# A change to a kernel

A Trainium2 kernel in raw Bass. Each change is traced through the code before it is run; then its result is given, and at the end why.

## The inputs

From the reference program:

~~~python
D_MODEL = 1024
BATCH = 1
SEQ = 128
DEPTH = 2
DEC_BATCH = 1
DEC_SEQ = 128
PAST_LEN = 128
GRID_W = 64
HEAD_DIM = 64
W_GROUP = D_MODEL // 4
H_GDN = W_GROUP // HEAD_DIM
H_RET = W_GROUP // HEAD_DIM
H_NAT = W_GROUP // HEAD_DIM
SC_WIDTH = W_GROUP
GDN_CONV = 3
SC_CONV = 3
CHUNK = 64
WIN_ROWS = 8
WIN_COLS = 16
QBLOCK = 128
ROPE_BASE = 10000.0
N_GROUPS = 4
EXPERTS_PER_GROUP = 8
N_EXPERTS = N_GROUPS * EXPERTS_PER_GROUP
TOP_K = 2
EXPERT_FF = 256
EPS = 1e-6
IN_SIZES = (3 * W_GROUP, W_GROUP, 2 * H_GDN, 2 * H_GDN, 3 * W_GROUP, W_GROUP, 3 * W_GROUP, 3 * SC_WIDTH)
IN_WIDTH = 3 * W_GROUP + W_GROUP + 4 * H_GDN + 4 * W_GROUP + 3 * W_GROUP + 3 * SC_WIDTH
kernel_name = 'hybrid_diffusion_parallel_heads_step'
~~~

The reference program's inputs, by name, type and shape:

~~~text
x_prompt: float32 [1, 128, 1024]
x_sample: float32 [1, 128, 1024]
state_gdn: float32 [1, 2, 2, 4, 64, 64]
state_ret: float32 [1, 2, 2, 4, 64, 64]
cache_nat_k: float32 [1, 2, 128, 4, 64]
cache_nat_v: float32 [1, 2, 128, 4, 64]
c: float32 [1, 1024]
c_ctx: float32 [1024]
ada_w: float32 [2, 1024, 6144]
ada_b: float32 [2, 6144]
norm_mix_w: float32 [2, 1024]
norm_ffn_w: float32 [2, 1024]
w_in: float32 [2, 1024, 3600]
gdn_conv_w: float32 [2, 3, 768]
gdn_a_log: float32 [2, 2, 4]
gdn_dt_bias: float32 [2, 2, 4]
gdn_norm_w: float32 [2, 64]
ret_gamma_logit: float32 [2, 2, 4]
nat_q_norm_w: float32 [2, 64]
nat_k_norm_w: float32 [2, 64]
nat_rpb: float32 [2, 4, 15, 31]
sc_conv_w: float32 [2, 3, 256]
w_out: float32 [2, 1024, 1024]
router_group_w: float32 [2, 1024, 4]
router_group_b: float32 [2, 4]
router_expert_w: float32 [2, 1024, 32]
router_expert_b: float32 [2, 32]
moe_w_gate: float32 [2, 32, 1024, 256]
moe_w_up: float32 [2, 32, 1024, 256]
moe_w_down: float32 [2, 32, 256, 1024]
~~~

## The kernel

This version passes the check below. Parts that the changes do not touch are left out, as marked.

~~~python
import math
from contextlib import ExitStack
import numpy as np
import concourse.bass as bass
from concourse import mybir
F32 = mybir.dt.float32
I32 = mybir.dt.int32
F32R = mybir.dt.float32r
ACT = mybir.ActivationFunctionType
ALU = mybir.AluOpType
AX = mybir.AxisListType
P = 128
D_MODEL, DEPTH = 1024, 2
KT = D_MODEL // P
NS = 2
TOK = NS * P
HEADS, HD = 4, 64
GRID_W, WIN_ROWS, WIN_COLS = 64, 8, 16
N_GROUPS, PER_GROUP, FF = 4, 8, 256
N_EXPERTS = N_GROUPS * PER_GROUP
QUAD, CAP = 4, 32
QUADS = N_EXPERTS // QUAD
GATE, UP, DOWN, DOWN_LAST = 0, 1, 3, 2
PIECES = 3
PIECE_LANDINGS = {GATE: QUADS, UP: QUADS, DOWN: QUADS, DOWN_LAST: 1}
PIECE_W = QUAD * 2048
ROUTER = N_GROUPS + N_EXPERTS
EPS = 1e-6
BIG = 1e30
QK_SCALE = HD ** -0.5
LEVELS = 7
RING, SLOT = 4, 6144
ADA_SLOTS, IN_SLOTS, OUT_SLOTS = 8, 5, 3
HEAD_SLOTS = ADA_SLOTS + IN_SLOTS + OUT_SLOTS
ADA_TILES = 6
ADA_FIRST = 3
ADA_UNITS = ADA_TILES * KT
def ada_piece(s, level):
    own = ADA_FIRST + (2 if s == 0 else 4)
    if level < 0:
        return own, 0, 2 * ADA_UNITS // 3
    if level == 0:
        return own, 2 * ADA_UNITS // 3, ADA_UNITS // 3
    if s == 0:
        return ADA_FIRST + 3, (level - 1) * (ADA_UNITS // 6), ADA_UNITS // 6
    return None, 0, 0
def inverse_count(s, level, g, transposed, lowest):
    per_group = 4 * (LEVELS - 1 - lowest) + 2
    if level == LEVELS - 1:
        return s * per_group + per_group - 1 + g
    return s * per_group + 4 * (level - lowest) + 2 * g + 1 + transposed
def slot_base(l, j):
    return l * (16 * HEAD_SLOTS // RING + 16 * PIECE_LANDINGS[j])
def head_landed(l, n):
    return slot_base(l, n % RING) + 16 * (n // RING + 1)
def piece_landed(l, q, i):
    turns = 1 if i == DOWN_LAST else q + 1
    return slot_base(l, i) + 16 * HEAD_SLOTS // RING + 16 * turns
def ada_load(i):
    return i if i < ADA_FIRST else i + IN_SLOTS
def in_load(i):
    return ADA_FIRST + i
def out_load(i):
    return ADA_SLOTS + IN_SLOTS + i
TOKCOLS = 16 + 2 * HEADS * HD
OUT_TILES = (4, 2, 2)
assert HEAD_SLOTS % RING == 0 and QUAD * CAP == P and QUAD * SLOT == RING * SLOT
def layout(*parts):
    at, out = 0, {}
    for name, width in parts:
        out[name] = slice(at, at + width)
        at += width
    return out, at
CONST, CONST_W = layout(
    ("ident", P), ("zeros", P), ("ones", P), ("blockones", P), ("upto_f", P), ("upto_b", P),
    ("after_f", P), ("after_b", P), ("rot", P), ("cos", P), ("sin", P), ("lag_f", P), ("lag_b", P),
    ("cross_f", P), ("cross_b", P), ("colmask", GRID_W), ("fold", 2 * ADA_TILES), ("idx", 2), ("prio", PER_GROUP),
    ("levels", 2 * LEVELS * P))
PARAM, PARAM_W = layout(
# ... lines 80 to 83 left out
ARENA, ARENA_W = layout(
# ... lines 85 to 87 left out
GROUP_W = 8 * 512
PER = dict(
# ... lines 90 to 106 left out
def build_trunk(nc, src, dst):
    with ExitStack() as ctx:
        def sb(name, *shape):
            return ctx.enter_context(nc.sbuf_tensor(name, list(shape), F32))
        def two_types(name, *shape):
            with nc.sbuf_tensor(name, list(shape), F32) as plain:
                pass
            rounded = ctx.enter_context(nc.sbuf_tensor(name + "_r", list(shape), F32R))
            return plain, rounded
        with nc.sbuf_tensor("ring_all", [P, RING * SLOT], F32) as ring_all:
# ... lines 117 to 119 left out
        hT, hT_r = two_types("hT", P, KT, TOK)
        const = sb("const", P, CONST_W)
        param, param_r = two_types("param", P, PARAM_W)
        arena, arena_r = two_types("arena", P, ARENA_W)
# ... lines 124 to 147 left out
        most = ctx.enter_context(nc.sbuf_tensor("most", [P, 1], I32))
        ps = ctx.enter_context(nc.psum_tensor("ps", [P, 8, 512], F32))
        sem = {name: ctx.enter_context(nc.semaphore(name)) for name in PER}
        slot_in = [ctx.enter_context(nc.semaphore(f"slot_in{j}")) for j in range(RING)]
        const_in = ctx.enter_context(nc.semaphore("const_in"))
        cond_in = ctx.enter_context(nc.semaphore("cond_in"))
        cond_zero = ctx.enter_context(nc.semaphore("cond_zero"))
        cond_e = ctx.enter_context(nc.semaphore("cond_silu"))
        state_out = ctx.enter_context(nc.semaphore("state_out"))
        kv_out = ctx.enter_context(nc.semaphore("kv_out"))
        y_out = ctx.enter_context(nc.semaphore("y_out"))
        gen = {name: ctx.enter_context(nc.semaphore("gen_" + name))
               for name in ("go", "in", "gu", "silu", "act", "tr", "t")}
        chain_dve = ctx.enter_context(nc.semaphore("chain_dve"))
        chain_act = ctx.enter_context(nc.semaphore("chain_act"))
        def C(name):
            return const[:, CONST[name]]
        def Q(name):
            return param[:, PARAM[name]]
        def A(name):
            return arena[:, ARENA[name]]
        def bc(ap, *shape):
            return ap.broadcast_to([P, *shape])
# ... lines 171 to 184 left out
        levels = C("levels").rearrange("p (d b c) -> p d b c", d=2, b=LEVELS)
        ident = C("ident")
        g0 = ARENA["natqk"].start
        def group(g, part):
            at = g0 + g * GROUP_W + part * 512
            return arena[:, at:at + 512].rearrange("p (h c) -> p h c", h=HEADS)
# ... lines 191 to 195 left out
        MOE, MOE_W = layout(
# ... lines 197 to 200 left out
        def M(name):
            return arena[:, MOE[name]]
# ... lines 203 to 214 left out
        def gate_rows(w, e, k):
            return piece[w][:, e, k * FF:(k + 1) * FF]
        def down_rows(kk, e, half):
            return piece[2][:, e, kk * D_MODEL + half * 512:kk * D_MODEL + (half + 1) * 512]
# ... lines 219 to 227 left out
        after = [C("after_f"), C("after_b")]
# ... lines 229 to 232 left out
        def bank(b, width=512):
            return ps[:, b, 0:width]
        def heads(ap):
            return ap.rearrange("p (h c) -> p h c", h=HEADS)
        def unit_slot(v):
            return 1 + v // 3, slice(v % 3 * 2 * P, (v % 3 + 1) * 2 * P)
        def tiles768(ap, cols):
            return ap.rearrange("p (k n) -> p k n", k=KT)[:, :, cols]
        def proj_bank(u):
            return (u + 2) % 8
        block = ctx.enter_context(nc.Block())
        def rise(layer, name, n):
            return layer * PER[name] + n
        class Links:
            def __init__(self):
                self.count = 0
            def next(self):
                self.count += 1
                return self.count
            def restart(self):
                self.count = 0
        @block.sync
        def _(sp):
            sp.dma_start(condT, src["condT"]).then_inc(cond_in, 16)
            def ring_in(n, what):
                rows, width = what
                sp.dma_start(ring[n % RING][:, 0:width], rows).then_inc(slot_in[n % RING], 16)
# ... lines 260 to 267 left out
            def head_slot(l, i):
                name, part, width, _, _ = loads[i]
                if name == "w_tok":
                    return src[name][l], width
                if name == "w_out":
                    return src[name][l][:, part:part + width], width
                return src[name][l, part], width
            def slot_free(l, i):
                if i < HEAD_SLOTS:
                    _, _, _, name, n = loads[i]
                    sp.wait_ge(sem[name], rise(l, name, n))
                else:
                    sp.wait_ge(sem["piece_mm"], rise(l, "piece_mm", i - HEAD_SLOTS + 1))
            def piece_in(i, four, landed):
                sp.dma_start(piece[i], four[:, :, i * 2048:(i + 1) * 2048].rearrange("e p r -> p e r")).then_inc(slot_in[landed], 16)
            def down_half_in(kk, four, landed):
                half = slice(kk * D_MODEL, (kk + 1) * D_MODEL)
                sp.dma_start(piece[2][:, :, half], four[:, :, 4096:SLOT][:, :, half].rearrange("e p r -> p e r")).then_inc(slot_in[landed], 16)
            for l in range(DEPTH):
                for i in range(HEAD_SLOTS):
# ... lines 288 to 292 left out
                    if l == 0 and i == 0:
                        sp.dma_start(xT[:], src["xT"]).then_inc(const_in, 16)
                        sp.dma_start(const[:], src["const"]).then_inc(const_in, 16)
                    if i == RING - 1:
                        if l > 0:
# ... lines 298 to 316 left out
        def _(pe):
            mm = nc.tensor.matmul
            def in_slot(l, i):
                pe.wait_ge(slot_in[i % RING], head_landed(l, i))
            with pe.Fori(0, DEPTH) as l:
                pe.wait_ge(cond_e, 1)
                pe.wait_ge(sem["layer_done"], rise(l, "layer_done", 1))
                def ada(i, bank_in, units=range(ADA_UNITS)):
                    if units[0] == 0:
                        in_slot(l, ada_load(i))
                    slot = ring[ada_load(i) % RING][:]
                    for u in units:
                        m, k = divmod(u, KT)
                        lead = 2 * (ADA_TILES - 1 - m)
                        j = 32 * (k % 4)
                        last = mm(ps[j:j + 32, bank_in, 0:P], condp[:, k, lead:lead + 32], slot[:, k * 768 + m * P:k * 768 + (m + 1) * P],
                                  start=u < 4, stop=u >= ADA_UNITS - 4, tile_position=(0, j), skip_group_check=True)
                    if units[-1] == ADA_UNITS - 1:
                        last.then_inc(sem["ada_mm"], 1)
                def ada_transpose(i, bank_out):
                    pe.wait_ge(const_in, 32)
                    pe.wait_ge(sem["ada_row"], rise(l, "ada_row", i + 1))
                    mm(ps[:, bank_out, 0:2 * ADA_TILES], adarow[:], C("fold"),
                       start=True, stop=True).then_inc(sem["ada_tr"], 1)
                def norm_sum(squares, part, bank_in, tiles):
                    pe.wait_ge(sem["norm_sq"], rise(l, "norm_sq", part))
                    for k in tiles:
                        last = mm(bank(bank_in, TOK), C("ones"), squares[:, k * TOK:(k + 1) * TOK], start=k == 0, stop=k == KT - 1)
                    if tiles[-1] == KT - 1:
                        last.then_inc(sem["norm_mm"], 1)
                for i in range(ADA_FIRST):
                    if i >= 2:
                        pe.wait_ge(sem["ada_row"], rise(l, "ada_row", i - 1))
                    ada(i, 6 + i % 2)
                    if i == 0:
                        norm_sum(norm, 1, 1, range(KT))
                    if i > 0:
                        if i > 1:
                            pe.wait_ge(sem["ada_dve"], rise(l, "ada_dve", i - 1))
                        ada_transpose(i - 1, 5)
                pe.wait_ge(sem["ada_dve"], rise(l, "ada_dve", ADA_FIRST - 1))
                ada_transpose(ADA_FIRST - 1, 5)
                pe.wait_ge(sem["h_act"], rise(l, "h_act", 1))
                pe.wait_ge(sem["h_dve"], rise(l, "h_dve", 1))
                slot = ring[in_load(0) % RING][:]
                in_slot(l, in_load(0))
                for s in range(NS):
                    for k in range(KT):
                        last = mm(bank(proj_bank(s)), hT[:, k, s * P:(s + 1) * P],
                                  slot[:, k * TOKCOLS + 16:(k + 1) * TOKCOLS], start=k == 0, stop=k == KT - 1)
                    last.then_inc(sem["proj_mm"], 1)
                for s in range(NS):
                    for k in range(KT):
                        last = mm(ps[:, proj_bank(2), 16 * s:16 * s + 16], hT[:, k, s * P:(s + 1) * P],
                                  slot[:, k * TOKCOLS:k * TOKCOLS + 16], start=k == 0, stop=k == KT - 1)
                last.then_inc(sem["proj_mm"], 1)
                free_of = {8: ("proj_dve", 1), 9: ("proj_dve", 2), 10: ("proj_dve", 3), 11: ("proj_act", 1),
                           12: ("proj_act", 2), 13: ("proj_act", 3), 14: ("proj_act", 4)}
                pe.wait_ge(sem["h_lo"], rise(l, "h_lo", 1))
                for v in range(12):
                    u = v + 3
                    if u in free_of:
                        name, n = free_of[u]
                        pe.wait_ge(sem[name], rise(l, name, n))
                    pe.wait_ge(sem["p_lo"], rise(l, "p_lo", v + 1))
                    i, cols = unit_slot(v)
                    low = tiles768(ring_r[in_load(i) % RING][:], cols)
                    for m in range(2):
                        out, tile = ps[:, proj_bank(u), m * TOK:(m + 1) * TOK], slice(m * P, (m + 1) * P)
                        for k in range(KT):
                            hi = pw_hi[v % 2][:, k, tile]
                            mm(out, hi, ph_hi[:, k, :], start=k == 0, stop=False)
                            mm(out, hi, h_lo[:, k, :], start=False, stop=False)
                            last = mm(out, low[:, k, tile], ph_hi[:, k, :], start=False, stop=k == KT - 1)
                    last.then_inc(sem["proj_mm"], 1)
                pe.wait_ge(sem["proj_act"], rise(l, "proj_act", 10))
                pe.wait_ge(sem["proj_dve"], rise(l, "proj_dve", 5))
                pe.wait_ge(sem["qk_sq"], rise(l, "qk_sq", 1))
                for b in range(4):
                    last = mm(bank(b), C("blockones"), norm[:, b * 512:(b + 1) * 512], start=True, stop=True)
                last.then_inc(sem["qk_mm"], 1)
                mm(bank(4), C("rot"), retqk[:, :, P:TOK], start=True, stop=True).then_inc(sem["rope_mm"], 1)
                ada(ADA_FIRST, 7)
                ada_transpose(ADA_FIRST, 6)
                pe.wait_ge(sem["pad_act"], rise(l, "pad_act", 1))
                pe.wait_ge(sem["pad_pool"], rise(l, "pad_pool", 1))
                pe.wait_ge(sem["qk_dve"], rise(l, "qk_dve", 1))
                for s in range(NS):
                    for j in range(2):
                        last = mm(ps[:, s, j * 256:(j + 1) * 256], natqk[:, j, s * P:(s + 1) * P],
                                  npad[:, j, s].rearrange("p i c -> p (i c)"), start=True, stop=True)
                for j in range(2):
                    last = mm(ps[:, 2, j * 256:(j + 1) * 256], natqk[:, j, P:TOK],
                              Q("ck")[:, j * 256:(j + 1) * 256], start=True, stop=True)
                last.then_inc(sem["nat_mm"], 1)
                pe.wait_ge(sem["rpad_act"], rise(l, "rpad_act", 1))
                pe.wait_ge(sem["rpad_pool"], rise(l, "rpad_pool", 1))
                pe.wait_ge(sem["ada_dve"], rise(l, "ada_dve", ADA_FIRST + 1))
                for s in range(NS):
                    for j in range(2):
                        last = mm(ps[:, 6 + s, j * 256:(j + 1) * 256], retqk[:, 2 + j, s * P:(s + 1) * P],
                                  rpad[:, j, s].rearrange("p i c -> p (i c)"), start=True, stop=True)
                last.then_inc(sem["ret_mm"], 1)
                for j in range(2):
                    last = nc.tensor.transpose(ps[:, 5, j * P:(j + 1) * P], retqk[:, 2 + j, 0:P], ident)
                last.then_inc(sem["ret_kt"], 1)
                ada(ADA_FIRST + 1, 3)
                pe.wait_ge(sem["nat_p"], rise(l, "nat_p", 1))
                for b in range(3):
                    for h in range(HEADS):
                        last = nc.tensor.transpose(ps[:, b, h * P:(h + 1) * P],
                                                   nat_s[:, (b * HEADS + h) * P:(b * HEADS + h + 1) * P], ident)
                last.then_inc(sem["nat_tr"], 1)
                ada_transpose(ADA_FIRST + 1, 4)
                pe.wait_ge(sem["nat_pt"], rise(l, "nat_pt", 1))
                for j in range(2):
                    for s in range(NS):
                        parts = [(vp[:, s, 1, j, i * P:(i + 1) * P], nat_t[:, (s * HEADS + 2 * j + i) * P:(s * HEADS + 2 * j + i + 1) * P])
                                 for i in range(2)]
                        if s == 1:
                            parts += [(cv[:, 2 * j + i, :], nat_t[:, (2 * HEADS + 2 * j + i) * P:(2 * HEADS + 2 * j + i + 1) * P])
                                      for i in range(2)]
                        for n, (v, p) in enumerate(parts):
                            last = mm(ps[:, 3, j * 256 + s * P:j * 256 + (s + 1) * P], v, p,
                                      start=n == 0, stop=n == len(parts) - 1)
                last.then_inc(sem["nat_o"], 1)
                pe.wait_ge(sem["ret_a"], rise(l, "ret_a", 1))
                pe.wait_ge(sem["ada_dve"], rise(l, "ada_dve", ADA_FIRST + 2))
                for j in range(2):
                    for s in range(NS):
                        parts = [(vp[:, s, 0, j, i * P:(i + 1) * P], ret_a[:, s, 2 * j + i, :]) for i in range(2)]
                        if s == 1:
                            parts += [(s_ret[:, d, j, :], qx[:, d, j, :]) for d in range(2)]
                        for n, (v, p) in enumerate(parts):
                            last = mm(ps[:, 4, j * 256 + s * P:j * 256 + (s + 1) * P], v, p,
                                      start=n == 0, stop=n == len(parts) - 1)
                last.then_inc(sem["ret_o"], 1)
                pe.wait_ge(sem["ret_kd"], rise(l, "ret_kd", 1))
                for d in range(2):
                    for j in range(2):
                        last = mm(ps[:, d, j * 256:(j + 1) * 256], ret_kd[:, d, j * P:(j + 1) * P],
                                  vp[:, 0, 0, j, :], start=True, stop=True)
                last.then_inc(sem["ret_sf"], 1)
                pe.wait_ge(sem["ret_og"], rise(l, "ret_og", 1))
                mm(bank(2), C("blockones"), ef.rearrange("p h c -> p (h c)"), start=True, stop=True).then_inc(sem["ret_mean"], 1)
                pe.wait_ge(sem["ret_sq"], rise(l, "ret_sq", 1))
                pe.wait_ge(sem["nat_out"], rise(l, "nat_out", 1))
                mm(bank(3), C("blockones"), eb.rearrange("p h c -> p (h c)"), start=True, stop=True).then_inc(sem["ret_var"], 1)
                pe.wait_ge(sem["ret_out"], rise(l, "ret_out", 1))
                pe.wait_ge(sem["ret_st"], rise(l, "ret_st", 1))
                def half_blocks(out, h, left, right):
                    for c in range(2):
                        part = slice(HD * c, HD * (c + 1))
                        last = mm(ps[part, out, h * P + HD * c:h * P + HD * (c + 1)], left[:, h, part], right[:, h, part],
                                  start=True, stop=True, tile_position=(0, HD * c), skip_group_check=True)
                    return last
                for s in range(NS):
                    tk = slice(s * P, (s + 1) * P)
                    if s == 1:
                        pe.wait_ge(sem["ada_dve"], rise(l, "ada_dve", ADA_FIRST + 4))
                        pe.wait_ge(sem["go_dve"], rise(l, "go_dve", 1))
                        pe.wait_ge(sem["gs_st"], rise(l, "gs_st", 1))
                    for d in range(2):
                        for h in range(HEADS):
                            gcol = gdec[:, s, d * 4 + h:d * 4 + h + 1]
                            mm(ps[:, 2 + d, h * P:(h + 1) * P], bc(gcol, P), upto[d], start=True, stop=False)
                            last = mm(ps[:, 2 + d, h * P:(h + 1) * P], upto[d], bc(gneg[:, s, d * 4 + h:d * 4 + h + 1], P),
                                      start=False, stop=True)
                        last.then_inc(sem["gr_mm"], 1)
                    if s == 0:
                        pe.wait_ge(sem["gpad_act"], rise(l, "gpad_act", 1))
# ... lines 488 to 492 left out
                    for d in range(2):
                        for h in range(HEADS):
                            bcol = beta[:, s, d * 4 + h:d * 4 + h + 1]
                            last = mm(ps[:, 4 + d, h * P:(h + 1) * P], bc(bcol, P), ident, start=True, stop=True)
                    last.then_inc(sem["gr_mm"], 1)
                    for d in range(2):
# ... lines 499 to 501 left out
                    for j in range(2):
                        last = nc.tensor.transpose(ps[:, 7, j * P:(j + 1) * P], qkv[:, 4 + j, tk], ident)
                    last.then_inc(sem["vt_mm"], 1)
                    pe.wait_ge(sem["gcol_exp"], rise(l, "gcol_exp", s + 1))
                    if s == 0:
                        for j in range(2):
                            last = nc.tensor.transpose(ps[:, 7, (2 + j) * P:(3 + j) * P], qkv[:, 2 + j, tk], ident)
                        last.then_inc(sem["ks_mm"], 1)
                    else:
                        for d in range(2):
                            for j in range(2):
                                last = mm(ps[:, 6, d * 256 + j * P:d * 256 + (j + 1) * P], qkv[:, 2 + j, tk],
                                          s_gdn[:, d, j, :], start=True, stop=True)
                        last.then_inc(sem["ks_mm"], 1)
                        pe.wait_ge(sem["vt_act"], rise(l, "vt_act", 2))
                        pe.wait_ge(sem["qd_g"], rise(l, "qd_g", 1))
                        for d in range(2):
                            for j in range(2):
                                last = mm(ps[:, 7, (2 * d + j) * P:(2 * d + j + 1) * P], qdec[:, d, j, :], upto[d], start=True, stop=True)
                        last.then_inc(sem["qd_mm"], 1)
                    i, first, count = ada_piece(s, -1)
                    if s == 1:
                        pe.wait_ge(sem["qd_exp"], rise(l, "qd_exp", 1))
                    ada(i, 6 + s, range(first, first + count))
                    for b in range(LEVELS):
                        for g in range(2):
                            n = (s * LEVELS + b) * 2 + g + 1
                            pe.wait_ge(sem["inv_c"], rise(l, "inv_c", n))
                            if b > 0:
                                pe.wait_ge(sem["inv_upd"], rise(l, "inv_upd", inverse_count(s, b - 1, g, 0, 0)))
                            elif g == 0:
                                pe.wait_ge(sem["gr_dec"], rise(l, "gr_dec", 2 * s + 2))
                            for h in range(HEADS):
                                if 0 < b < LEVELS - 1:
                                    last = half_blocks(2 + g, h, group(g, 6), group(g, 3))
                                else:
                                    last = mm(ps[:, 2 + g, h * P:(h + 1) * P], group(g, 6)[:, h, :],
                                              group(g, 3)[:, h, :] if b else ident, start=True, stop=True)
                            last.then_inc(sem["inv_dmm"], 1)
                        i, first, count = ada_piece(s, b)
                        if b == 0:
                            ada(i, 6 + s, range(first, first + count))
                            continue
                        if b == 1:
                            pe.wait_ge(sem["z_dve"], rise(l, "z_dve", s + 1))
                            pe.wait_ge(sem["kd_dve"], rise(l, "kd_dve", 1))
                            ada_transpose(ADA_FIRST + 2 + 2 * s, 7 - s)
                        now = count if b == LEVELS - 1 else count // 2
                        if now:
                            ada(i, 6, range(first, first + now))
                        for g in range(2):
                            m = (s * (LEVELS - 1) + b - 1) * 2 + g + 1
                            pe.wait_ge(sem["inv_dev"], rise(l, "inv_dev", m))
                            pe.wait_ge(sem["inv_upd"], rise(l, "inv_upd", inverse_count(s, b - 1, g, 1, 0)))
                            for out, left, right in ((4 + g, group(g, 4), group(g, 5)), (g, group(g, 5), group(g, 4))):
                                if out >= 4 and b == LEVELS - 1:
                                    continue
                                for h in range(HEADS):
                                    if 1 < b < LEVELS - 1:
                                        last = half_blocks(out, h, left, right)
                                    else:
                                        last = mm(ps[:, out, h * P:(h + 1) * P], left[:, h, :], right[:, h, :], start=True, stop=True)
                                last.then_inc(sem["inv_umm"], 1)
                        if now < count:
                            ada(i, 6, range(first + now, first + count))
# ... lines 567 to 573 left out
                            last = mm(ps[:, 2 + g, h * HD:(h + 1) * HD], group(g, 4)[:, h, :],
                                      z[:, g, h * HD:(h + 1) * HD], start=True, stop=True)
                        last.then_inc(sem["vn_mm"], 1)
                    pe.wait_ge(sem["vn_dve"], rise(l, "vn_dve", 2 * s + 2))
                    pe.wait_ge(sem["ada_dve"], rise(l, "ada_dve", ADA_FIRST + 4 + s))
                    if s == 1:
                        pe.wait_ge(sem["qd_dve"], rise(l, "qd_dve", 1))
                    for j in range(2):
                        parts = [(group(g, 7)[:, 2 * j + i, :], group(g, 1)[:, 2 * j + i, :]) for g in range(2) for i in range(2)]
                        if s == 1:
                            parts += [(s_gdn[:, d, j, :], qdec[:, d, j, :]) for d in range(2)]
                        for n, (v, p) in enumerate(parts):
                            last = mm(ps[:, 6, j * P:(j + 1) * P], v, p, start=n == 0, stop=n == len(parts) - 1)
                    last.then_inc(sem["go_mm"], 1)
                    if s == 0:
                        pe.wait_ge(sem["kd_dve"], rise(l, "kd_dve", 1))
                        for g in range(2):
                            for j in range(2):
                                last = mm(ps[:, 4 + g, j * 256:(j + 1) * 256], kdg[:, g, j * P:(j + 1) * P],
                                          group(g, 7)[:, 2 * j:2 * j + 2, :].rearrange("p i c -> p (i c)"),
                                          start=True, stop=True)
                        last.then_inc(sem["gs_mm"], 1)
                pe.wait_ge(sem["gn_sq"], rise(l, "gn_sq", 1))
                mm(bank(7), C("blockones"), group(0, 3).rearrange("p h c -> p (h c)"), start=True, stop=True).then_inc(sem["gn_mm"], 1)
                pe.wait_ge(sem["gn_out"], rise(l, "gn_out", 1))
                pe.wait_ge(sem["nat_out"], rise(l, "nat_out", 1))
                pe.wait_ge(sem["sc_dve"], rise(l, "sc_dve", 1))
                first = [sum(OUT_TILES[:i]) for i in range(OUT_SLOTS + 1)]
                for i, tiles in enumerate(OUT_TILES):
                    in_slot(l, out_load(i))
                    slot = ring[out_load(i) % RING][:]
                    for m in range(tiles):
                        f = first[i] + m
                        for k in range(KT):
                            at = (k * tiles + m) * P
                            last = mm(ps[:, f // 2, (f % 2) * TOK:(f % 2 + 1) * TOK], slot[:, at:at + P],
                                      hT[:, k, :], start=k == 0, stop=k == KT - 1)
                    last.then_inc(sem["out_mm"], 1)
                    if i > 0:
                        norm_sum(norm2, 1 + i, 5, range(first[i - 1], first[i]))
                norm_sum(norm2, 1 + OUT_SLOTS, 5, range(first[-2], KT))
                pe.wait_ge(sem["h_act"], rise(l, "h_act", 2))
                pe.wait_ge(sem["h_dve"], rise(l, "h_dve", 2))
                rw = Q("router_w").rearrange("p (k n) -> p k n", k=KT)
                for s in range(NS):
                    for k in range(KT):
                        last = mm(ps[:, 0, 64 * s:64 * s + ROUTER], hT[:, k, s * P:(s + 1) * P], rw[:, k, :],
                                  start=k == 0, stop=k == KT - 1)
                last.then_inc(sem["route_mm"], 1)
                for s in range(NS):
                    for half in range(2):
                        for k in range(4):
                            last = nc.tensor.transpose(ps[:, 2 + 2 * s + half, k * P:(k + 1) * P], hT[:, 4 * half + k, s * P:(s + 1) * P], ident)
                        last.then_inc(sem["ht_mm"], 1)
                pe.wait_ge(sem["route_oh"], rise(l, "route_oh", 1))
                mm(ps[:, 1, 0:32], upto[0], mask[:, 0], start=True, stop=True)
                mm(ps[:, 1, 32:64], upto[0], mask[:, 1], start=True, stop=False)
                mm(ps[:, 1, 32:64], C("ones"), mask[:, 0], start=False, stop=True)
                mm(ps[:, 1, 64:96], C("ones"), mask[:, 0], start=True, stop=False)
                mm(ps[:, 1, 64:96], C("ones"), mask[:, 1], start=False, stop=True).then_inc(sem["rank_mm"], 1)
                def piece_here(q, i):
                    pe.wait_ge(slot_in[i], piece_landed(l, q, i))
                def gather(q):
                    pe.wait_ge(sem["sel"], rise(l, "sel", q // 2 + 1))
                    for half in range(2):
                        for k in range(4):
                            for s in range(NS):
                                at = (4 * half + k) * P
                                last = mm(ps[:, 5 + half, k * P:(k + 1) * P], ht[:, s, at:at + P], sel_cols[:, s, q * P:(q + 1) * P],
                                          start=s == 0, stop=s == 1)
                        last.then_inc(sem["ga_mm"], 1)
                def weights_turned(q):
                    pe.wait_ge(sem["selw"], rise(l, "selw", q // 2 + 1))
                    if q > 0:
                        pe.wait_ge(sem["st_act"], rise(l, "st_act", q))
                    for s in range(NS):
                        last = nc.tensor.transpose(ps[:, 7, TOK + s * P:TOK + (s + 1) * P], selw_cols[:, s, q * P:(q + 1) * P], ident)
                    last.then_inc(sem["st_mm"], 1)
                def gate_up(q):
                    pe.wait_ge(sem["ga_act"], rise(l, "ga_act", q + 1))
                    pe.wait_ge(sem["ga_dve"], rise(l, "ga_dve", q + 1))
                    for w, landed in enumerate((GATE, UP)):
                        piece_here(q, landed)
                        for k in range(KT):
                            for e in range(QUAD):
                                rows = slice(CAP * e, CAP * (e + 1))
                                last = mm(ps[rows, 4, w * FF:(w + 1) * FF], xg[:, q % 2, k, rows], gate_rows(w, e, k),
                                          start=k == 0, stop=k == KT - 1, tile_position=(0, CAP * e), skip_group_check=True)
                        last.then_inc(sem["piece_mm"], 1)
                def down(q):
                    for kk in range(2):
# ... lines 665 to 668 left out
                        for half in range(2):
                            for e in range(QUAD):
                                rows = slice(CAP * e, CAP * (e + 1))
                                last = mm(ps[rows, 5 + half, :], act_t[:, kk * P + CAP * e:kk * P + CAP * (e + 1)], down_rows(kk, e, half),
                                          start=kk == 0, stop=kk == 1, tile_position=(0, CAP * e), skip_group_check=True)
                            if kk == 1 and half == 0:
                                last.then_inc(sem["d_mm"], 1)
                    last.then_inc(sem["piece_mm"], 1)
                def scatter(q):
                    for f in range(KT):
# ... lines 679 to 683 left out
                        last = mm(ps[:, f // 2, (f % 2) * TOK:(f % 2 + 1) * TOK], ysb[:, f * P:(f + 1) * P], sel_t[:, q % 2, :],
                                  start=q == 0 and f % 2 == 0, stop=q == QUADS - 1, skip_group_check=True)
                        if q == QUADS - 1 and f % 2:
                            last.then_inc(sem["y_mm"], 1)
# ... lines 688 to 692 left out
                with pe.If(fullest < CAP + 1):
# ... lines 694 to 696 left out
                    for q in range(QUADS):
# ... lines 698 to 703 left out
                        for kk in range(2):
                            last = nc.tensor.transpose(ps[:, 7, kk * P:(kk + 1) * P], gat[:, kk * P:(kk + 1) * P], ident)
                        last.then_inc(sem["tr_mm"], 1)
                        pe.wait_ge(sem["act_t"], rise(l, "act_t", q + 1))
# ... lines 708 to 713 left out
                with pe.Else():
# ... lines 715 to 723 left out
                    for b in range(4):
                        mm(bank(b), C("zeros"), const[:, 0:512], start=True, stop=True, skip_group_check=True)
                    w_gu = ring[0][:, 0:4096].rearrange("p (w k n) -> p k w n", w=2, k=KT)
                    w_d = ring[0][:, 4096:6144].rearrange("p (k n) -> p k n", k=2)
                    with pe.Fori(0, N_EXPERTS) as e:
# ... lines 729 to 736 left out
                        for s in range(NS):
                            for kk in range(2):
                                last = nc.tensor.transpose(ps[:, 7, kk * TOK + s * P:kk * TOK + (s + 1) * P],
                                                           xg[:, s, kk, :], ident)
                        last.then_inc(gen["tr"], 1)
                        pe.wait_ge(gen["t"], e + 1)
                        for f in range(KT):
                            for kk in range(2):
                                last = mm(ps[:, f // 2, (f % 2) * TOK:(f % 2 + 1) * TOK], w_d[:, kk, f * P:(f + 1) * P], gen_t[:, kk, :],
                                          start=False, stop=True, skip_group_check=True)
                        last.then_inc(gen["go"], 1)
                    pe.wait_ge(gen["go"], N_EXPERTS + 1)
# ... lines 749 to 754 left out
        def _(act):
            go = nc.scalar.activation
            def logs_and_exps():
                act.preload_act_table_set("natural_log_exp_and_others")
            def silus():
                act.preload_act_table(ACT.Silu)
# ... lines 761 to 764 left out
            with act.Fori(0, DEPTH) as l:
# ... lines 766 to 769 left out
                def square_sums():
                    at = 0
                    for i, tiles in enumerate(OUT_TILES):
                        act.wait_ge(sem["res_dve"], rise(l, "res_dve", i + 1))
                        go(norm2[:, at * TOK:(at + tiles) * TOK], xT[:, at:at + tiles, :].rearrange("p k t -> p (k t)"),
                           ACT.Square).then_inc(sem["norm_sq"], 1)
                        at += tiles
                def inverse_rms(n):
                    act.wait_ge(sem["norm_mm"], rise(l, "norm_mm", n))
                    go(rstd[:], bank(1 if n == 1 else 5, TOK), ACT.Ln, bias=EPS, scale=1.0 / D_MODEL).then_inc(chain_act, 1)
                    act.wait_ge(chain_act, links.next())
                    go(rstd[:], rstd[:], ACT.Exp, scale=-0.5).then_inc(sem["norm_rs"], 1)
                def modulate(n):
                    act.wait_ge(sem["h_scaled"], rise(l, "h_scaled", n + 1))
                    which, sh = (0, 0) if n == 1 else (1, 24)
                    for k in range(4):
                        for s in range(NS):
                            t = hT[:, k, s * P:(s + 1) * P]
                            last = go(t, t, ACT.Identity, bias=adaT[:, sh + k, s:s + 1], scale=scale1[:, which, k, s:s + 1])
                    last.then_inc(sem["h_act"], 1)
                def ada_rows(i, bank_in):
                    act.wait_ge(sem["ada_mm"], rise(l, "ada_mm", i + 1))
                    if i > 0:
                        act.wait_ge(sem["ada_tr"], rise(l, "ada_tr", i))
                    go(adarow[:], ps[:, bank_in, 0:P], ACT.Copy).then_inc(sem["ada_row"], 1)
# ... lines 795 to 802 left out
                def unit_high(v):
                    i, cols = unit_slot(v)
                    if v % 3 == 0:
                        n = in_load(i)
                        act.wait_ge(slot_in[n % RING], head_landed(l, n))
                    if v > 1:
                        act.wait_ge(sem["proj_mm"], rise(l, "proj_mm", v + 2))
                    go(pw_hi[v % 2], tiles768(ring[in_load(i) % RING][:], cols), ACT.Copy).then_inc(sem["p_hi"], 1)
                def copy_unit(u, out, how=ACT.Copy):
                    act.wait_ge(sem["proj_mm"], rise(l, "proj_mm", u + 1))
                    go(out, bank(proj_bank(u)), how).then_inc(sem["proj_act"], 1)
# ... lines 814 to 935 left out
                def gathered(q):
                    act.wait_ge(sem["ga_mm"], rise(l, "ga_mm", 2 * q + 1))
                    go(xg[:, q % 2, 0:4, :].rearrange("p k c -> p (k c)"), bank(5), ACT.Copy).then_inc(sem["ga_act"], 1)
                    act.wait_ge(sem["st_mm"], rise(l, "st_mm", q + 1))
                    go(sel_t[:, q % 2, :], ps[:, 7, TOK:2 * TOK], ACT.Copy).then_inc(sem["st_act"], 1)
# ... lines 941 to 966 left out
        def _(dve):
            V = nc.vector
# ... lines 969 to 971 left out
            with dve.Fori(0, DEPTH) as l:
# ... lines 973 to 977 left out
                dve.wait_ge(chain_dve, links.next())
                def ada_columns(i, bank_out):
                    dve.wait_ge(sem["ada_tr"], rise(l, "ada_tr", i + 1))
                    m = slice(ADA_TILES * i, ADA_TILES * (i + 1))
                    tt(adaT[:, m, :], ps[:, bank_out, 0:2 * ADA_TILES].rearrange("p (m s) -> p m s", s=NS),
                       bc(Q("ada_b")[:, m].unsqueeze(2), ADA_TILES, NS), ALU.add).then_inc(sem["ada_dve"], 1)
                def norm_scale(n, at, name):
                    return stt(scale1[:, n], adaT[:, at:at + KT, :], 1.0, bc(Q(name).unsqueeze(2), KT, NS), ALU.add, ALU.mult)
                def modulate(n):
# ... lines 987 to 993 left out
                    else:
                        for half in range(2):
                            k4 = slice(4 * half, 4 * half + 4)
                            tt(hT[:, k4, :], xT[:, k4, :], bc(rstd[:].unsqueeze(1), 4, TOK), ALU.mult).then_inc(sem["h_scaled"], 1)
                    dve.wait_ge(sem["h_scaled"], rise(l, "h_scaled", 2 * n))
# ... lines 999 to 1022 left out
                def unit_low(v):
                    dve.wait_ge(sem["p_hi"], rise(l, "p_hi", v + 1))
                    i, cols = unit_slot(v)
                    tt(tiles768(ring_r[in_load(i) % RING][:], cols), tiles768(ring[in_load(i) % RING][:], cols), pw_hi[v % 2],
                       ALU.subtract).then_inc(sem["p_lo"], 1)
                def conv_tap(tap, out, inp, taps, tiles):
                    for m in range(tiles):
                        k = taps[:, 3 * m + tap:3 * m + tap + 1]
                        t = inp[:, m, :, tap:tap + P]
                        o = out(m)
                        last = ts(o, t, k, None, ALU.mult) if tap == 0 else stt(o, t, k, o, ALU.mult, ALU.add)
                    return last
# ... lines 1035 to 1133 left out
                def states(out, first):
                    for i in range(2):
                        lo = slice(64 * i, 64 * i + 64)
                        last = copy(out[lo], ps[lo, first:first + 2, :].rearrange("p d (j n) -> p d j n", j=2)[:, :, :, 192 * i:192 * i + HD])
                    return last
# ... lines 1139 to 1151 left out
                for s in range(NS):
# ... lines 1153 to 1192 left out
                    for b in range(LEVELS):
                        for g in range(2):
                            n = (s * LEVELS + b) * 2 + g + 1
                            t, t_t = group(g, 3), group(g, 4)
                            if b == 0:
                                dve.wait_ge(sem["inv_dmm"], rise(l, "inv_dmm", n))
                                tt(t, heads(bank(2 + g)), bc(ident.unsqueeze(1), HEADS, P), ALU.add).then_inc(sem["inv_upd"], 1)
                                tt(t_t, group(g, 6), bc(ident.unsqueeze(1), HEADS, P), ALU.add).then_inc(sem["inv_upd"], 1)
                                continue
                            dve.wait_ge(sem["inv_upd"], rise(l, "inv_upd", inverse_count(s, b - 1, g, 1, 0)))
# ... lines 1203 to 1229 left out
                def residual(gate, tiles):
                    for f in tiles:
                        for s in range(NS):
                            t = xT[:, f, s * P:(s + 1) * P]
                            last = stt(t, ps[:, f // 2, (f % 2) * TOK + s * P:(f % 2) * TOK + (s + 1) * P],
                                       adaT[:, gate + f, s:s + 1], t, ALU.mult, ALU.add)
                    return last
# ... lines 1237 to 1314 left out
                for g in range(N_GROUPS):
                    eight = slice(g * PER_GROUP, (g + 1) * PER_GROUP)
                    if g == N_GROUPS - 1:
                        dve.wait_ge(sem["flag"], rise(l, "flag", 1))
                    tt(sel[:, :, eight, :], bc(C("cross_f")[:, 0:CAP].unsqueeze(1).unsqueeze(1), 2, PER_GROUP, CAP),
                       bc(rank[:, :, eight].unsqueeze(3), 2, PER_GROUP, CAP), ALU.is_equal).then_inc(sem["sel"], 1)
                def gathered(q):
                    dve.wait_ge(sem["ga_mm"], rise(l, "ga_mm", 2 * q + 2))
                    copy(xg[:, q % 2, 4:8, :].rearrange("p k c -> p (k c)"), bank(6)).then_inc(sem["ga_dve"], 1)
# ... lines 1324 to 1352 left out
        def _(pool):
            G = nc.gpsimd
            G.memset(condp[:], 0.0).then_inc(cond_zero, 1)
            with pool.Fori(0, DEPTH) as l:
# ... lines 1357 to 1419 left out
                for g in range(N_GROUPS):
                    eight = slice(g * PER_GROUP, (g + 1) * PER_GROUP)
                    pool.wait_ge(sem["sel"], rise(l, "sel", g + 1))
                    G.tensor_tensor(selw[:, :, eight, :], sel[:, :, eight, :], bc(comb[:, :, eight].unsqueeze(3), 2, PER_GROUP, CAP), ALU.mult)\
                     .then_inc(sem["selw"], 1)
def constants():
# ... lines 1426 to 1428 left out
    def put(name, a):
        c[:, CONST[name]] = a
    put("ident", k == m)
    put("ones", 1.0)
    put("blockones", k // HD == m // HD)
# ... lines 1434 to 1452 left out
    put("colmask", np.tile(np.where(inside, 0.0, -BIG), (P // GRID_W, 1)))
# ... lines 1454 to 1463 left out
def kernel(x_prompt, x_sample, state_gdn, state_ret, cache_nat_k, cache_nat_v, c, c_ctx,
# ... lines 1465 to 1470 left out
    A = np.asarray
    def feat(a):
        a = A(a)
        return np.swapaxes(a.reshape(*a.shape[:-1], -1, P), -1, -2)
    def rows(a):
        a = A(a)
        return np.moveaxis(a.reshape(*a.shape[:-2], -1, P, a.shape[-1]), -3, -2)
# ... lines 1478 to 1497 left out
    def put(name, a):
        par[:, :, PARAM[name]] = a
    def everywhere(a):
        return np.broadcast_to(A(a).reshape(DEPTH, 1, -1), (DEPTH, P, A(a)[0].size))
    def pair(a):
        return np.concatenate([A(a), A(a)], 1)[:, :, None]
# ... lines 1504 to 1538 left out
    nc = _bacc.Bacc("TRN2", target_bir_lowering=False, num_devices=1)
    arrays = dict(xT=xT, condT=condT, const=constants(), param=par, ada_w=ada, w_feat=w_feat, w_tok=w_tok, w_out=w_o, moe=moe)
    arrays = {n: np.ascontiguousarray(a) for n, a in arrays.items()}
    src = {n: nc.dram_tensor(f"in_{n}", list(a.shape), F32, kind="ExternalInput").ap() for n, a in arrays.items()}
    outs = dict(yT=(P, KT, TOK), nkT=(DEPTH, P, 2, P), nv=(DEPTH, P, 2, 2, HD), s_ret=(DEPTH, P, 4 * HD), s_gdn=(DEPTH, P, 4 * HD))
    dst = {n: nc.dram_tensor(f"out_{n}", list(shape), F32, kind="ExternalOutput").ap() for n, shape in outs.items()}
# ... lines 1545 to 1547 left out
    def state(a):
        return np.asarray(a).reshape(DEPTH, 2, HD, 2, 2, HD).transpose(0, 3, 4, 1, 2, 5).reshape(1, DEPTH, 2, HEADS, HD, HD)
# ... lines 1550 to 1554 left out
~~~

## The check

Each version is built for the chip and then run in the instruction-level simulator with its race detector on. The run must end, and the outputs must be finite and agree with the reference within bounds. A version can fail by a data race, a semaphore race, a deadlock, NaN or inf, wrong values, a read of memory that it has not written, or a refusal by the build. The simulator fills memory that was never written with NaN and refuses most reads of bytes that still belong to an earlier tile.

## Change 1, to the kernel above

~~~diff
--- before.py
+++ after.py
@@ -344,6 +344,9 @@
                         last = mm(bank(bank_in, TOK), C("ones"), squares[:, k * TOK:(k + 1) * TOK], start=k == 0, stop=k == KT - 1)
                     if tiles[-1] == KT - 1:
                         last.then_inc(sem["norm_mm"], 1)
+                def keep_busy(bank_out, times, cols=slice(0, 512)):
+                    for _ in range(times):
+                        mm(ps[:, bank_out, cols], ident, const[:, cols], start=True, stop=True, skip_group_check=True)
                 for i in range(ADA_FIRST):
                     if i >= 2:
                         pe.wait_ge(sem["ada_row"], rise(l, "ada_row", i - 1))
@@ -356,6 +359,7 @@
                         ada_transpose(i - 1, 5)
                 pe.wait_ge(sem["ada_dve"], rise(l, "ada_dve", ADA_FIRST - 1))
                 ada_transpose(ADA_FIRST - 1, 5)
+                keep_busy(7, 2)
                 pe.wait_ge(sem["h_act"], rise(l, "h_act", 1))
                 pe.wait_ge(sem["h_dve"], rise(l, "h_dve", 1))
                 slot = ring[in_load(0) % RING][:]
@@ -398,6 +402,7 @@
                 mm(bank(4), C("rot"), retqk[:, :, P:TOK], start=True, stop=True).then_inc(sem["rope_mm"], 1)
                 ada(ADA_FIRST, 7)
                 ada_transpose(ADA_FIRST, 6)
+                keep_busy(5, 3)
                 pe.wait_ge(sem["pad_act"], rise(l, "pad_act", 1))
                 pe.wait_ge(sem["pad_pool"], rise(l, "pad_pool", 1))
                 pe.wait_ge(sem["qk_dve"], rise(l, "qk_dve", 1))
@@ -421,6 +426,7 @@
                     last = nc.tensor.transpose(ps[:, 5, j * P:(j + 1) * P], retqk[:, 2 + j, 0:P], ident)
                 last.then_inc(sem["ret_kt"], 1)
                 ada(ADA_FIRST + 1, 3)
+                keep_busy(4, 8)
                 pe.wait_ge(sem["nat_p"], rise(l, "nat_p", 1))
                 for b in range(3):
                     for h in range(HEADS):
@@ -428,6 +434,7 @@
                                                    nat_s[:, (b * HEADS + h) * P:(b * HEADS + h + 1) * P], ident)
                 last.then_inc(sem["nat_tr"], 1)
                 ada_transpose(ADA_FIRST + 1, 4)
+                keep_busy(3, 1)
                 pe.wait_ge(sem["nat_pt"], rise(l, "nat_pt", 1))
                 for j in range(2):
                     for s in range(NS):
@@ -459,9 +466,11 @@
                 last.then_inc(sem["ret_sf"], 1)
                 pe.wait_ge(sem["ret_og"], rise(l, "ret_og", 1))
                 mm(bank(2), C("blockones"), ef.rearrange("p h c -> p (h c)"), start=True, stop=True).then_inc(sem["ret_mean"], 1)
+                keep_busy(7, 1)
                 pe.wait_ge(sem["ret_sq"], rise(l, "ret_sq", 1))
                 pe.wait_ge(sem["nat_out"], rise(l, "nat_out", 1))
                 mm(bank(3), C("blockones"), eb.rearrange("p h c -> p (h c)"), start=True, stop=True).then_inc(sem["ret_var"], 1)
+                keep_busy(7, 2)
                 pe.wait_ge(sem["ret_out"], rise(l, "ret_out", 1))
                 pe.wait_ge(sem["ret_st"], rise(l, "ret_st", 1))
                 def half_blocks(out, h, left, right):
@@ -523,6 +532,7 @@
                     if s == 1:
                         pe.wait_ge(sem["qd_exp"], rise(l, "qd_exp", 1))
                     ada(i, 6 + s, range(first, first + count))
+                    keep_busy(6 + s, 2, slice(P, 512))
                     for b in range(LEVELS):
                         for g in range(2):
                             n = (s * LEVELS + b) * 2 + g + 1
@@ -541,6 +551,8 @@
                         i, first, count = ada_piece(s, b)
                         if b == 0:
                             ada(i, 6 + s, range(first, first + count))
+                            if s == 1:
+                                keep_busy(7, 2, slice(P, 512))
                             continue
                         if b == 1:
                             pe.wait_ge(sem["z_dve"], rise(l, "z_dve", s + 1))
@@ -593,8 +605,10 @@
                                           group(g, 7)[:, 2 * j:2 * j + 2, :].rearrange("p i c -> p (i c)"),
                                           start=True, stop=True)
                         last.then_inc(sem["gs_mm"], 1)
+                keep_busy(0, 1)
                 pe.wait_ge(sem["gn_sq"], rise(l, "gn_sq", 1))
                 mm(bank(7), C("blockones"), group(0, 3).rearrange("p h c -> p (h c)"), start=True, stop=True).then_inc(sem["gn_mm"], 1)
+                keep_busy(0, 2)
                 pe.wait_ge(sem["gn_out"], rise(l, "gn_out", 1))
                 pe.wait_ge(sem["nat_out"], rise(l, "nat_out", 1))
                 pe.wait_ge(sem["sc_dve"], rise(l, "sc_dve", 1))
@@ -612,6 +626,7 @@
                     if i > 0:
                         norm_sum(norm2, 1 + i, 5, range(first[i - 1], first[i]))
                 norm_sum(norm2, 1 + OUT_SLOTS, 5, range(first[-2], KT))
+                keep_busy(7, 6)
                 pe.wait_ge(sem["h_act"], rise(l, "h_act", 2))
                 pe.wait_ge(sem["h_dve"], rise(l, "h_dve", 2))
                 rw = Q("router_w").rearrange("p (k n) -> p k n", k=KT)
@@ -625,12 +640,14 @@
                         for k in range(4):
                             last = nc.tensor.transpose(ps[:, 2 + 2 * s + half, k * P:(k + 1) * P], hT[:, 4 * half + k, s * P:(s + 1) * P], ident)
                         last.then_inc(sem["ht_mm"], 1)
+                keep_busy(7, 2)
                 pe.wait_ge(sem["route_oh"], rise(l, "route_oh", 1))
                 mm(ps[:, 1, 0:32], upto[0], mask[:, 0], start=True, stop=True)
                 mm(ps[:, 1, 32:64], upto[0], mask[:, 1], start=True, stop=False)
                 mm(ps[:, 1, 32:64], C("ones"), mask[:, 0], start=False, stop=True)
                 mm(ps[:, 1, 64:96], C("ones"), mask[:, 0], start=True, stop=False)
                 mm(ps[:, 1, 64:96], C("ones"), mask[:, 1], start=False, stop=True).then_inc(sem["rank_mm"], 1)
+                keep_busy(7, 2)
                 def piece_here(q, i):
                     pe.wait_ge(slot_in[i], piece_landed(l, q, i))
                 def gather(q):
~~~

### Trace

1. Hunks in diff order.
   - `keep_busy` is defined: `times` matmuls of `ident` by `const[:, cols]` into `ps[:, bank_out, cols]`, all `start=True, stop=True, skip_group_check=True`, with no semaphore.
   - (7,2) before the `h_act` wait.
   - (5,3) after `ada_transpose(ADA_FIRST, 6)`.
   - (4,8) after `ada(ADA_FIRST + 1, 3)`.
   - (3,1) before the `nat_pt` wait.
   - (7,1) after `ret_mean`, and (7,2) after `ret_var`.
   - (6+s, 2, columns 128:512) after the level −1 piece of `ada`.
   - (7, 2, columns 128:512) after the level 0 piece when s = 1.
   - (0,1) before the `gn_sq` wait, and (0,2) after `gn_mm`.
   - (7,6) after the last `norm_sum`.
   - (7,2) after `ht_mm`, and (7,2) after `rank_mm`.

2. Operands. `const[:, 0:512]` is `ident`, `zeros`, `ones`, `blockones`, and columns 128:512 drop the first. Both operands are F32 in SBUF with 128 partitions. The output is at most 512 fp32, one bank, which the Trainium skill's PSUM page allows. Is `const` loaded before the first call? `ada_transpose` has already executed `pe.wait_ge(const_in, 32)`, and the `xT` and `const` loads give 16 each, so 32 means both have landed. Nothing shown rewrites `const` later. No semaphore count changes.

3. First call, bank 7. `ada(1, 7)` wrote it. At i = 2, `ada_transpose(1, 5)` waited for `ada_row` 2, the ACT copy out of bank 7. Bank 7 is next written by unit u = 5, since (5+2)%8 = 7, on the same PE queue, whose matmuls complete in order. Closed.

4. Bank 5, 3 times. Units 3 and 11 used it. Before `qk_mm`, PE waits for `proj_act` 10 and `proj_dve` 5, which together match the 15 increments of `proj_mm` (two tokens, one gate group, twelve units). Bank 5's next writer is the `ret_kt` transpose. Closed.

5. Bank 4, 8 times, placed ahead of the `nat_p` wait. `rope_mm` filled bank 4. Could its reader still be running? The preceding `ret_mm` reads `retqk[:, 2 + j, P:TOK]` and `rpad`, the rotated keys and queries, behind `rpad_act` and `rpad_pool`. Rotated values cannot exist before bank 4 is read. The reader's line is left out, so this closes by dataflow rather than by a quoted wait.

6. Bank 3, once. `ada_transpose(ADA_FIRST + 1, 4)` waited for `ada_row` 5, so the ACT copy out of bank 3 is complete. `nat_o` then starts fresh groups there. Closed.

7. Bank 7 around `ret_mean` and `ret_var`. `ret_mm` wrote banks 6 and 7; `ret_o` consumed all of `ret_a` after `pe.wait_ge(sem["ret_a"], ...)`, so both score banks have been read. Closed.

8. Bank 6+s at level −1. `ada_piece(0, -1)` gives i = 5, first 0, count 2*48//3 = 32. `ada(5, 6, range(0, 32))` runs u = 0..31; the quadrant is j = 32*(k%4), and `start=u < 4` opens one group per quadrant at columns 0:128. `stop` comes only for u >= 44, so all four groups stay open. Level 0 gives first 32, count 16: `ada(5, 6, range(32, 48))`, every one with start False, meant to add to the same columns.

9. Now `keep_busy(6, 2, slice(P, 512))` falls between those two pieces. Its columns 128:512 do not touch the bytes at 0:128. Do disjoint columns protect the open sums? The Trainium skill's PSUM page says they do not: a matmul with the first flag clears the written-bits over the whole 2 KiB bank in every quadrant it writes, whichever bytes it covers. This matmul writes 128 partitions, so all four quadrants lose their bits for columns 0:128. It sets bits again only on 128:512.

10. Run on: u = 32 (m = 4, k = 0, j = 0) finds clear bits and overwrites columns 0:128 of quadrant 0; u = 33, 34, 35 do the same in quadrants 1 to 3. Units 36..47 then add. The sums of u = 0..31, tiles m = 0..3, are gone. The `condp` window `lead = 2 * (ADA_TILES - 1 - m)` places tiles on different rows of the same 32-row output. Rows for m = 0..3 therefore receive only what units 32..47 put there, which is zero from the zero-filled window. `fold` then produces those tiles without their modulation.

11. Does another line restore them? `ada_rows` copies `ps[:, bank_in, 0:P]` once after `ada_mm`; `ada_columns` adds only the bias to the folded result. No line recomputes units 0..31. At s = 1 the same happens in bank 7 with i = 7. The loss is finite, and `skip_group_check=True` appears on both sides. The kernel itself relies on bank-wide clearing in `scatter`, with `start=q == 0 and f % 2 == 0`: the second half-bank has no start and needs its bits cleared by the first.

12. Is the damage visible? i = 5 fills `adaT` tiles 30..35 and i = 7 tiles 42..47. `modulate` uses shift `sh = 24` plus k for k = 0..3 on ACT, and its DVE part is partly left out. Forty-eight tiles are six sets of eight: 30 and 31 finish the second shift, 32..39 would be its scale and 40..47 the final gate. All feed the expert path and the `yT` residual.

13. Level 0, s = 1: `keep_busy(7, 2, slice(P, 512))` follows the last unit, whose `ada_mm` releases the ACT copy of bank 7 columns 0:128. No PE wait separates them, so ACT may read the bank while PE writes it. The bytes are disjoint, but the PSUM page calls two engines on one bank and quadrant a collision. This is a real secondary hazard, dependent on timing and on whether the detector works by bank or by byte. Earlier, the `qd_exp` wait precedes the level −1 call in bank 7. For s = 0, bank 6 may have readers of the omitted products; those lines are left out.

14. Bank 0 calls: the last inverse update reads bank 0 into `group(g, 4)`, which `vn_mm` consumed, and `vn_dve` was awaited. The next writer is `out_mm`. Bank 7 after `norm_sum`: `gn_out` was awaited, which needs bank 7. The calls after `ht_mm` and `rank_mm` precede the first `st_mm` into bank 7. All close.

15. Weighing: the lost partial sums occur on every schedule, in both sequences and both layers. The bank 7 overlap in step 13 is possible and could be reported earlier as a bank conflict, but its bytes are disjoint. No deadlock, unwritten read or build refusal was found. The forecast is finite, wrong modulation and outputs outside the bounds.

Verdict before the run: it gives wrong values (chance of passing: 10 in 100).

### Result

The version failed with a data race.

~~~text
PsumBankConflict: PSUM bank conflict (core 0): Activation READ(ps) and the earlier PE WRITE(ps) both use PSUM bank 7, partitions 0-31, and nothing orders them: the earlier instruction is PE instruction #1439 and engine Activation is only synchronized with PE instructions through #1437.
Prior Instruction I-2021 :  PE Matmult out=[dt.float32@ps_set+3712:[[4096, 128], [1, 384]]] in=[dt.float32@const_set+128:[[3798, 128], [1, 384]], dt.float32@const_set:[[3798, 128], [1, 128]]] start_tensor_calc=True stop_tensor_calc=True tile_size=(128, 128) tile_position=(0, 0) 
Current Instruction I-4049 : ACT Activation wait:S[ada_tr]>=R[Activation_tmp_4026] out=[dt.float32@adarow_set:[[128, 128], [1, 128]]] in=[dt.float32@ps_set+3584:[[4096, 128], [1, 128]], 0, 1, 0] func=ActivationFunctionType.Copy  update:S[ada_row]++1
~~~

## Trying a fix

Step 13 found the reported fault: PE #1439 writes ps+3712, bank 7, beyond #1437, while the Activation copy into adarow reads ps+3584. Steps 8 to 10 found the second one. Bank 7 filler must follow the ada_row wait; level −1 filler must precede the group's first start.

~~~diff
--- before.py
+++ after.py
@@ -532,6 +532,6 @@
                     if s == 1:
                         pe.wait_ge(sem["qd_exp"], rise(l, "qd_exp", 1))
+                    keep_busy(6 + s, 2, slice(P, 512))
                     ada(i, 6 + s, range(first, first + count))
-                    keep_busy(6 + s, 2, slice(P, 512))
                     for b in range(LEVELS):
                         for g in range(2):
@@ -552,6 +552,4 @@
                         if b == 0:
                             ada(i, 6 + s, range(first, first + count))
-                            if s == 1:
-                                keep_busy(7, 2, slice(P, 512))
                             continue
                         if b == 1:
@@ -559,4 +557,6 @@
                             pe.wait_ge(sem["kd_dve"], rise(l, "kd_dve", 1))
                             ada_transpose(ADA_FIRST + 2 + 2 * s, 7 - s)
+                            if s == 1:
+                                keep_busy(7, 2, slice(P, 512))
                         now = count if b == LEVELS - 1 else count // 2
                         if now:
~~~

At s = 1, ada_transpose(7, 6) waits for ada_row 8, so the copy out of bank 7 is over, and no printed line uses that bank again before gn_mm. Filler ahead of level −1 clears bits before any sum is open. No semaphore count changes. The remaining risk is a left-out reader of columns 128:512, or a later filler call that the stopped run never reached; both seem small. Chance of passing: 88 in 100.

The patched version passed the check.

The run confirms that the reported race is gone. The loss of units 0 to 31 was not run alone, so that hunk is not separately proven, and the patched version was not run on a chip. The patch cures both faults and keeps all fillers, but bank 7's pair no longer fills the stretch before the level 1 waits. Neither "must" is strict: without a start flag, either filler could stand between the pieces, ahead of the matmul that raises `ada_mm`.

## Why change 1 failed

The deciding rule is in the Trainium skill's PSUM page and in the message: order is needed per bank and quadrant, not per byte. Before the change, the matmul that raises `ada_mm` was also the last PE write into the bank ahead of the copy, so the increment covered them all. No start flag fell into that bank between the two `ada` pieces either, which kept the written-bits of the open sums.

A chip would be at risk too: the page measures a PE write against a ScalarE read in one bank and quadrant as `PSUM_COLLISION`, with wrong data likely.

The trace in hindsight. Step 13 found the exact site, then called it dependent "on whether the detector works by bank or by byte", and step 15 ranked it second because "its bytes are disjoint". That contradicts the PSUM page the trace had just cited, which guards by bank and quadrant. The order was also decidable: `last.then_inc(sem["ada_mm"], 1)` sits before the filler and no later semaphore reaches that ACT copy, so it is unordered on every schedule. A race detector reports that during the run, before any output is compared.

Steps 8 to 12 hold by the page's rule on the zero region.

Step 13 also left bank 6 readers at s = 0 open. `ada(5, 6, ...)` writes all four quadrants of that bank right beside the filler, with no wait between them, so by bank and quadrant the filler needs no order that the `ada` writes did not already need.

To carry over. When filler matmuls are added to a PSUM bank, check whether any come after the increment that releases a reader of the same quadrants of that bank and before a wait for that reader, even at disjoint columns. Also check whether their start flag clears a group still open there.
